# A change to a kernel

A Trainium2 kernel in Tile for eight cores. Each change is traced through the code before it is run; then its result is given, and at the end why.

## The inputs

From the reference program:

~~~python
D_MODEL = 1024
BATCH = 1
SEQ = 1024
DEPTH = 1
CHUNK = 64
Q_BLOCK = 128
EPS = 1e-6
DIFF_HEADS = 8
DIFF_DH = 64
DIFF_W = DIFF_HEADS * 2 * DIFF_DH
CH_HEADS = 8
CH_DH = 64
CH_W = CH_HEADS * CH_DH
CH_LEFT = 8
REL_CLIP = 128
PEER_HEADS = 8
PEER_NKEYS = 128
PEER_NEXP = PEER_NKEYS * PEER_NKEYS
PEER_DKEY = 128
PEER_TOPK = 16
PEER_BLOCK = 128
IN_SIZES = (DIFF_W, DIFF_W, DIFF_W, CH_W, CH_W, CH_W, D_MODEL, D_MODEL)
IN_COLS = sum(IN_SIZES)
IN_SPLITS = tuple(int(s) for s in np.cumsum(IN_SIZES)[:-1])
kernel_name = "hybrid_diffattn_chunkattn_peer"
_drawn_inputs = setup_float32
def setup_float32(seed: int = 0) -> dict:
    key = jax.random.key(0)
    ks = jax.random.split(key, 20)
    n = jax.random.normal
    f32 = jnp.float32
    L, D = DEPTH, D_MODEL
    return {
        "x": n(ks[0], (BATCH, SEQ, D), f32),
        "norm1_w": 1.0 + 0.02 * n(ks[1], (L, D), f32),
        "w_in": n(ks[2], (L, D, IN_COLS), f32) * D ** -0.5,
        "b_gate": 0.01 * n(ks[3], (L, 2 * D), f32),
        "diff_lq1": 0.1 * n(ks[4], (L, DIFF_DH), f32),
        "diff_lk1": 0.1 * n(ks[5], (L, DIFF_DH), f32),
        "diff_lq2": 0.1 * n(ks[6], (L, DIFF_DH), f32),
        "diff_lk2": 0.1 * n(ks[7], (L, DIFF_DH), f32),
        "diff_subln_w": 1.0 + 0.02 * n(ks[8], (L, 2 * DIFF_DH), f32),
        "chunk_rel_bias": 0.1 * n(ks[9], (L, CH_HEADS, 2 * REL_CLIP + 1), f32),
        "w_branch_diff": n(ks[10], (L, DIFF_W, D), f32) * DIFF_W ** -0.5,
        "w_branch_chunk": n(ks[11], (L, CH_W, D), f32) * CH_W ** -0.5,
        "w_out": n(ks[12], (L, D, D), f32) * D ** -0.5,
        "norm2_w": 1.0 + 0.02 * n(ks[13], (L, D), f32),
        "peer_wq": n(ks[14], (L, D, PEER_HEADS * PEER_DKEY), f32) * D ** -0.5,
        "peer_keys": n(ks[15], (L, PEER_HEADS, 2, PEER_NKEYS, PEER_DKEY // 2), f32) * (PEER_DKEY // 2) ** -0.5,
        "peer_u": n(ks[16], (L, PEER_NEXP, D), f32) * D ** -0.5,
        "peer_v": n(ks[17], (L, PEER_NEXP, D), f32) * D ** -0.5,
        "final_norm_w": 1.0 + 0.02 * n(ks[18], (D,), f32),
    }
def setup_float32(seed=0):
    import zlib
    import numpy as np
    out = dict(_drawn_inputs(seed))
    spreads = {}
    factors = {'norm1_w': 3.607,
     'b_gate': 8.0,
     'diff_lk1': 4.352,
     'diff_lq2': 4.58,
     'diff_subln_w': 6.741,
     'chunk_rel_bias': 8.0,
     'norm2_w': 8.0,
     'peer_wq': 4.093,
     'peer_keys': 4.087,
     'peer_u': 4.519,
     'peer_v': 4.069,
     'final_norm_w': 2.907}
    for name, (base, spread) in spreads.items():
        noise = np.random.default_rng([zlib.crc32(name.encode()), seed]).standard_normal(out[name].shape)
        drawn = base * np.exp(spread * noise) if base else spread * noise
        out[name] = __import__('jax').numpy.asarray(drawn.astype(out[name].dtype))
    for name, factor in factors.items():
        out[name] = (out[name] * factor).astype(out[name].dtype)
    return out
def setup_inputs():
    return {k: jnp.asarray(v).astype(jnp.bfloat16) for k, v in setup_float32(0).items()}
~~~

## The kernel

This version passes the check below. Parts that the changes do not touch are left out, as marked.

~~~python
import numpy as np
import ml_dtypes
# ... lines 3 to 9 stand in the diff
GROUPS = [list(range(8))]
NEG = -1e30
EPS = 1e-6
LAM_INIT = 0.2
def input_shard_spec():
    return {}
def _tables():
    k = np.arange(1024)
    pos = np.zeros((8, 2, 1024), np.float32)
    cor = np.zeros((8, 128, 128), np.float32)
    q = np.arange(128)[:, None]
    kk = np.arange(128)[None, :]
    for h in range(8):
        sl = 2.0 ** -(h + 1)
        pos[h, 0] = sl * (k // 32 * 32)
        pos[h, 1] = sl * (k % 32)
        cor[h] = np.where(kk // 64 > q // 64, NEG, np.where(kk > q, -2.0 * sl * (kk - q), 0.0))
    m4 = np.where((q >= 64) & (kk < 64), NEG, 0.0)
# ... lines 28 to 143 stand in the diff
    nc = tc.nc
    pid = nc.partition_id()
    x, w_in = ins["x"][0], ins["w_in"][0]
    out = outs[0][0]
    pos_np, cor_np, msk_np = _tables()
    pos_d = nc.inline_tensor(pos_np, name="c_pos")
    cor_d = nc.inline_tensor(cor_np, name="c_cor")
    msk_d = nc.inline_tensor(msk_np, name="c_msk")
    tab = np.array([(a << 4) | b for a, b in PAIRS], np.int32)
    tab_d = nc.inline_tensor(np.ascontiguousarray(np.broadcast_to(tab, (128, 50))), name="c_tab")
    tn_d = nc.dram_tensor("toep", [128, 768], BF)
    LIMIT = 207 * 1024
    with tc.sbuf_pool(name="mem", bufs=1) as mem, tc.psum_pool(name="ps", bufs=1) as pp:
# ... lines 157 to 166 left out
        for nm, kb, ph in BIG:
            reserved[nm] = find(int(kb * 1024), ph)
        def T(shape, dtype, name, ph):
            size = int(np.prod(shape[1:])) * (2 if dtype in (BF, F16) else 4)
            size = (size + 31) // 32 * 32
            off = reserved[name] if name in reserved else find(size, ph)
            return mem.tile(list(shape), dtype, name=name, offset=off)
        rots = {}
        def R(shape, dtype, name, bufs, ph):
            if name not in rots:
                rots[name] = [0, [T(shape, dtype, f"{name}_{i}", ph) for i in range(bufs)]]
            rots[name][0] += 1
            return rots[name][1][rots[name][0] % bufs]
        def ps2(name="s2"):
            return pp.tile([128, 1024], F32, name=name, tag="s2", bufs=2)
        def ps1(shape=(128, 512), dtype=F32, name="t1"):
# ... lines 183 to 198 stand in the diff
        junk = T([128, 1024], BF, "junk", (0, 6))
        iof = T([128, 128], F32, "iof", (0, 0))
        nc.gpsimd.iota(iof[:], pattern=[[1, 128]], base=0, channel_multiplier=0, allow_small_or_imprecise_dtypes=True)
        iop = T([128, 1], F32, "iop", (0, 0))
        nc.gpsimd.iota(iop[:], pattern=[[1, 1]], base=0, channel_multiplier=1, allow_small_or_imprecise_dtypes=True)
        iot = T([128, 128], I32, "iot", (0, 3))
        nc.gpsimd.iota(iot[:], pattern=[[1, 128]], base=0, channel_multiplier=0)
        idb = T([128, 128], BF, "idb", (0, 6))
        nc.vector.tensor_scalar(out=idb[:], in0=iof[:], scalar1=iop[:], scalar2=None, op0=ALU.is_equal)
        idh = T([128, 128], F16, "idh", (0, 6))
        nc.vector.tensor_copy(out=idh[:], in_=idb[:])
        idf = T([128, 128], F32, "idf", (0, 6))
        nc.vector.tensor_copy(out=idf[:], in_=idb[:])
        onef = T([128, 128], F32, "onef", (0, 1.5))
# ... lines 213 to 221 stand in the diff
        n1r = T([8, 128], BF, "n1r", (0, 0))
        nc.sync.dma_start(out=n1r[:], in_=ins["norm1_w"][0].rearrange("(a p) -> a p", p=128))
        def load_w(j):
            c0, wd = [None, (1024, 128), (3072, 64), (3584, 64)][j]
# ... lines 226 to 280 stand in the diff
        tabi = T([128, 50], I32, "tabi", (0, 3))
        nc.sync.dma_start(out=tabi[:], in_=tab_d[:])
        Wg3 = wv3[:, :, 4608:6656]
# ... lines 284 to 291 stand in the diff
            nc.vector.tensor_scalar(out=tmp, in0=ss, scalar1=1.0 / n, scalar2=EPS, op0=ALU.mult, op1=ALU.add)
            nc.gpsimd.tensor_tensor(out=dst, in0=tmp, in1=mhalf[:, 0:dst.shape[1]], op=ALU.pow)
        w1p = ps1([128, 8], BF, "w1p")
        nc.tensor.transpose(w1p[:], n1r[:], idb[0:8, 0:8])
        w1c = T([128, 8], F32, "w1c", (0, 2))
        nc.vector.tensor_copy(out=w1c[:], in_=w1p[:])
        ss = T([128, 9], F32, "ss", (0, 2))
        rs = T([128, 9], F32, "rs", (0, 2))
        rt = T([128, 9], F32, "rt", (0, 0))
        rsb = T([128, 1024], F32, "rsb", (0, 0.5))
# ... lines 302 to 312 stand in the diff
            rp = ps2("rp")[:, 0:512]
            for i in range(4):
                dg = R([128, 128], F32, "dg", 2, (0, 0))
                nc.vector.tensor_scalar(out=dg[:], in0=idf[:], scalar1=rs[:, hf * 4 + i:hf * 4 + i + 1], scalar2=None, op0=ALU.mult)
                nc.tensor.matmul(rp[:, i * 128:(i + 1) * 128], lhsT=onef[:], rhs=dg[:], start=True, stop=True)
            nc.scalar.copy(out=rsb[:, hf * 512:(hf + 1) * 512], in_=rp)
        L, H = slice(0, 64), slice(64, 128)
        def project(col, hf, ps):
            store_qk(col, hf, project_mm(col, hf, ps))
# ... lines 322 to 362 stand in the diff
                nc.tensor.matmul(pv[:], lhsT=xT[:, d, i * 128:(i + 1) * 128], rhs=Wv[:, d, :], start=d == 0, stop=d == 7)
# ... lines 364 to 379 stand in the diff
            square_x(i)
        nc.scalar.activation(out=junk[:], in_=xo[:], func=AF.Square, accum_out=ss[:, 8:9])
        spread_rs(1)
        rsqrt_mean(rs[:, 8:9], ss[:, 8:9], 1024.0, rt[:, 8:9])
        lp = T([128, 2, 64], F32, "lp", (0, 1))
        ld = T([128, 2], F32, "ld", (0, 1))
        lam = T([128, 1], F32, "lam", (0, 1))
        for i in range(2):
            nc.vector.tensor_tensor(out=lp[:, i, :], in0=lamv[:, 2 * i, :], in1=lamv[:, 2 * i + 1, :], op=ALU.mult)
        nc.vector.reduce_sum(out=ld[:], in_=lp[:], axis=AX.X)
        le = T([128, 2], F32, "le", (0, 1))
        nc.scalar.activation(out=le[:], in_=ld[:], func=AF.Exp)
        nc.vector.tensor_tensor(out=lam[:], in0=le[:, 1:2], in1=le[:, 0:1], op=ALU.subtract)
        nc.vector.tensor_scalar(out=lam[:], in0=lam[:], scalar1=-LAM_INIT, scalar2=None, op0=ALU.add)
        cc = relr[:, 256:257]
        nc.vector.tensor_tensor(out=BT[:, 4, :], in0=T0[:], in1=msk[:, 1, :], op=ALU.add)
        nc.vector.tensor_tensor(out=BT[:, 0, :], in0=msk[:, 0, :], in1=cc.broadcast_to([128, 128]), op=ALU.add)
        nc.vector.tensor_copy(out=BT[:, 1:3, :], in_=cc.unsqueeze(2).broadcast_to([128, 2, 128]))
        cp = ps1([128, 24], BF, "cp")
        nc.tensor.transpose(cp[:], colr[0:24, :], idb[0:24, 0:24])
        colc = T([128, 24], F32, "colc", (0, 2))
        nc.vector.tensor_scalar(out=colc[:, 0:16], in0=cp[:, 0:16], scalar1=0.5, scalar2=None, op0=ALU.mult)
        nc.vector.tensor_copy(out=colc[:, 16:24], in_=cp[:, 16:24])
        osd = T([128, 8, 128], F16, "osd", (0.4, 2))
        osc = T([128, 8, 64], F16, "osc", (0.4, 2))
        ofd = T([128, 8, 128], F32, "ofd", (0.4, 1))
# ... lines 406 to 411 left out
        def softmax_T(s, n, qb, j):
            nb = n // 128
            nc.vector.reduce_max(out=mx[:, qb, j:j + 1], in_=s[:, 0:n], axis=AX.X, negate=True)
            p = R([128, 1024], F16, "p", 2, (0.4, 1))
            nc.scalar.activation(out=p[:, 0:n], in_=s[:, 0:n], func=AF.Exp, bias=mx[:, qb, j:j + 1], accum_out=zz[:, qb, j:j + 1])
            nc.vector.reciprocal(out=zr[:, qb, j:j + 1], in_=zz[:, qb, j:j + 1])
            pt = ps1([128, 8, 128], F16, "pt")
            for b in range(nb):
                nc.tensor.transpose(pt[:, b, :], p[:, b * 128:(b + 1) * 128], idh[:])
            pT = R([128, 8, 128], F16, "pT", 2, (0.4, 1))
            if (qb + j) % 2 == 0:
                nc.scalar.copy(out=pT[:, 0:nb, :], in_=pt[:, 0:nb, :])
# ... lines 424 to 426 left out
        def attend(qb):
            qs = slice(qb * 128, (qb + 1) * 128)
            n = (qb + 1) * 128
            po = ps1([128, 320], F32, "po")
            for j in range(2):
                s = ps2()
# ... lines 433 to 440 stand in the diff
                for b in range(qb + 1):
                    nc.tensor.matmul(po[:, j * 128:(j + 1) * 128], lhsT=pT[:, b, :], rhs=Vt[:, b, 0:128], start=b == 0, stop=b == qb)
            b0 = max(0, qb - 4)
            nb = qb + 1 - b0
            n = nb * 128
# ... lines 446 to 453 stand in the diff
            for b in range(nb):
                nc.tensor.matmul(po[:, 256:320], lhsT=pT[:, b, :], rhs=Vt[:, b0 + b, 128:192], start=b == 0, stop=b == nb - 1)
            t1 = R([128, 128], F32, "t1", 2, (0.4, 1))
            nc.vector.tensor_scalar(out=t1[:], in0=po[:, 0:128], scalar1=zr[:, qb, 0:1], scalar2=None, op0=ALU.mult)
            t2 = R([128, 128], F32, "t2", 2, (0.4, 1))
            nc.vector.tensor_scalar(out=t2[:], in0=po[:, 128:256], scalar1=zr[:, qb, 1:2], scalar2=lam[:], op0=ALU.mult, op1=ALU.mult)
            nc.vector.tensor_tensor(out=ofd[:, qb, :], in0=t1[:], in1=t2[:], op=ALU.add)
            nc.scalar.activation(out=junk[:, 0:128], in_=ofd[:, qb, :], func=AF.Square, accum_out=oss[:, qb:qb + 1])
            rsqrt_mean(ors[:, qb:qb + 1], oss[:, qb:qb + 1], 128.0, ort[:, qb:qb + 1])
# ... lines 463 to 472 stand in the diff
            values(i, psf)
        for qb in range(4, 8):
            attend(qb)
        with tc.manual_schedule(engines={mybir.EngineType.PE}):
            ord_ = T([128, 8, 128], F16, "ord", (0.6, 2))
            orc = T([128, 8, 64], F16, "orc", (0.6, 2))
# ... lines 479 to 482 left out
            with tc.collective(replica_groups=GROUPS, shared_outs=[ord_[:], orc[:]], sems=2) as cl:
                i0 = cl.remote_dma_broadcast_einops(orc[:], osc[:], remote_sem=cl.sems[0], rearrange="R p S f -> S p R f")
                i1 = cl.remote_dma_broadcast_einops(ord_[:], osd[:], remote_sem=cl.sems[1], rearrange="R p S f -> S p R f")
                cl.wait_inc(cl.sems[0], i0, acquire=[orc[:]])
                cl.wait_inc(cl.sems[1], i1, acquire=[ord_[:]])
            wbd = T([128, 8, 1024], BF, "wbd", (0.6, 2))
            wbc = T([128, 4, 1024], BF, "wbc", (0.6, 2))
            wot = T([128, 8, 1024], BF, "wot", (0.6, 2))
            wq = T([128, 8, 1024], BF, "wq", (0.6, 3))
            nc.sync.dma_start(out=wbd[:], in_=ins["w_branch_diff"][0].rearrange("(a p) c -> p a c", p=128))
            nc.sync.dma_start(out=wbc[:], in_=ins["w_branch_chunk"][0].rearrange("(a p) c -> p a c", p=128))
            nc.sync.dma_start(out=wot[:], in_=ins["w_out"][0].rearrange("(a p) c -> p a c", p=128))
            nc.sync.dma_start(out=wq[:], in_=ins["peer_wq"][0].rearrange("(a p) c -> p a c", p=128))
            w1x = w1c[:].unsqueeze(2)
            rpo = psf([128, 128], F32, "rpo")
            dgo = T([128, 128], F32, "dgo", (0.6, 1.5))
            nc.gpsimd.tensor_scalar(out=dgo[:], in0=idf[:], scalar1=rs[:, 8:9], scalar2=None, op0=ALU.mult)
            nc.tensor.matmul(rpo[:], lhsT=onef[:], rhs=dgo[:], start=True, stop=True)
            xw = T([128, 8, 128], F32, "xw", (0.6, 1.5))
            nc.gpsimd.tensor_tensor(out=xw[:], in0=xoT[:], in1=w1x.broadcast_to([128, 8, 128]), op=ALU.mult)
            xgT = T([128, 8, 128], F16, "xgT", (0.6, 2))
            nc.vector.tensor_tensor(out=xgT[:], in0=xw[:], in1=rpo[:].unsqueeze(1).broadcast_to([128, 8, 128]), op=ALU.mult)
            gt = T([128, 16, 128], F16, "gt", (0.6, 2))
            def gate(c4):
                pg = (psf if c4 < 2 else ps1)([128, 4, 128], F32, "pg")
                for i in range(4):
                    c = c4 * 4 + i
                    for d in range(8):
                        nc.tensor.matmul(pg[:, i, :], lhsT=Wg[:, d, c * 128:(c + 1) * 128], rhs=xgT[:, d, :], start=d == 0, stop=d == 7)
                for i in range(4):
                    c = c4 * 4 + i
                    nc.scalar.activation(out=gt[:, c, :], in_=pg[:, i, :], func=AF.Tanh, scale=0.5, bias=colc[:, c:c + 1])
            KBD = T([128, 8, 256], BF, "KBD", (0.6, 3))
            nc.gpsimd.memset(KBD[:], 0.0)
# ... lines 517 to 519 left out
            nc.vector.tensor_copy(out=KBD[0:64, :, 0:128], in_=tk[0:64, :, :])
            nc.vector.tensor_copy(out=KBD[64:128, :, 128:256], in_=tk[64:128, :, :])
            for c4 in range(4):
                gate(c4)
            odT = T([128, 8, 128], F16, "odT", (2, 2))
            ocT = T([128, 4, 128], F16, "ocT", (2, 2))
            tp = ps1([128, 4, 128], F16, "tpc")
            for h in range(4):
                nc.tensor.transpose(tp[:, h, :], orc[:, 2 * h:2 * h + 2, :].rearrange("p a b -> p (a b)"), idh[:])
            nc.scalar.copy(out=ocT[:], in_=tp[:])
            tp = ps1([128, 8, 128], F16, "tpo")
            for h in range(8):
                nc.tensor.transpose(tp[:, h, :], ord_[:, h, :], idh[:])
            nc.vector.tensor_copy(out=odT[:], in_=tp[:])
            mgT = T([128, 8, 128], F16, "mgT", (2, 2))
            for c4 in range(2):
                pd = ps1([128, 4, 128], F32, "pd")
                for i in range(4):
                    cs = slice((c4 * 4 + i) * 128, (c4 * 4 + i + 1) * 128)
                    for h in range(8):
                        nc.tensor.matmul(pd[:, i, :], lhsT=wbd[:, h, cs], rhs=odT[:, h, :], start=h == 0, stop=h == 7)
                pc = ps1([128, 4, 128], F32, "pc")
                for i in range(4):
                    cs = slice((c4 * 4 + i) * 128, (c4 * 4 + i + 1) * 128)
                    for h in range(4):
                        nc.tensor.matmul(pc[:, i, :], lhsT=wbc[:, h, cs], rhs=ocT[:, h, :], start=h == 0, stop=h == 3)
                c8 = slice(c4 * 4, c4 * 4 + 4)
                m1 = R([128, 4, 128], F32, "m1", 2, (2, 2))
                m2 = R([128, 4, 128], F32, "m2", 2, (2, 2))
# ... lines 549 to 555 stand in the diff
            h1w = T([128, 8, 128], F32, "h1w", (2, 2))
            sq = T([128, 8, 128], BF, "sq", (2, 2))
            h1h = T([128, 8, 128], F16, "h1h", (2, 3))
            pss = ps1([128, 128], F32, "pss")
            pst = psf([128, 1], F32, "pst")
            for c4 in range(2):
                c8 = slice(c4 * 4, c4 * 4 + 4)
                pw = ps1([128, 4, 128], F32, "pw")
                for i in range(4):
                    cs = slice((c4 * 4 + i) * 128, (c4 * 4 + i + 1) * 128)
                    for d in range(8):
                        nc.tensor.matmul(pw[:, i, :], lhsT=wot[:, d, cs], rhs=mgT[:, d, :], start=d == 0, stop=d == 7)
                nc.vector.scalar_tensor_tensor(out=h1T[:, c8, :], in0=pw[:], scalar=0.5, in1=xoT[:, c8, :], op0=ALU.mult, op1=ALU.add)
                nc.scalar.activation(out=sq[:, c8, :], in_=h1T[:, c8, :], func=AF.Square)
                nc.vector.tensor_tensor(out=h1w[:, c8, :], in0=h1T[:, c8, :], in1=colc[:, 16 + c4 * 4:20 + c4 * 4].unsqueeze(2).broadcast_to([128, 4, 128]), op=ALU.mult)
                nc.scalar.copy(out=h1h[:, c8, :], in_=h1w[:, c8, :])
            for i in range(8):
                nc.tensor.matmul(pss[:], lhsT=oneb[:], rhs=sq[:, i, :], start=i == 0, stop=i == 7)
            for i in range(8):
# ... lines 575 to 582 stand in the diff
            x2A = [T([128, 8, 8, 64], F16, f"x2A{i}", (1.6, 5)) for i in range(2)]
            with tc.collective(replica_groups=GROUPS, shared_outs=[x2A[0][:], x2A[1][:]], sems=2) as cl:
                incs = []
                for i in range(2):
                    ts_ = slice(i * 64, (i + 1) * 64)
                    nc.vector.reciprocal(out=rq[:, ts_], in_=rq[:, ts_])
                    nc.vector.tensor_tensor(out=x2T[:, i, :, :], in0=h1w[:, :, ts_], in1=rq[:, ts_].unsqueeze(1).broadcast_to([128, 8, 64]), op=ALU.mult)
                    incs.append(cl.remote_dma_broadcast_einops(x2A[i][:].rearrange("p r a b -> p r (a b)"), x2T[:, i, :, :].rearrange("p a b -> p (a b)"),
                                                               remote_sem=cl.sems[i], repeat="R p f -> S p R f"))
                for i in range(2):
                    cl.wait_inc(cl.sems[i], incs[i], acquire=[x2A[i][:]])
            hR = T([128, 8, 128], F32, "hR", (1.6, 3.9))
            exchange(hR[:], h1T[:], rearrange="R p S f -> S p R f")
            hg = [T([128, 2, 8, 128], BF, f"hg{i}", (3, 6)) for i in range(8)]
            phs = {}
            def hidden(lo, hi):
                for u in range(lo, hi):
                    e, hf = u // 2, u % 2
# ... lines 601 to 607 stand in the diff
        with tc.manual_schedule(engines={mybir.EngineType.PE, mybir.EngineType.Activation}):
            qT = T([128, 8, 128], F16, "qT", (3, 3))
            for hh in range(2):
                pq = ps1(name="pqq")
                for i in range(4):
                    h = hh * 4 + i
                    for d in range(8):
                        nc.tensor.matmul(pq[:, i * 128:(i + 1) * 128], lhsT=wq[:, d, h * 128:(h + 1) * 128], rhs=h1h[:, d, :], start=d == 0, stop=d == 7)
                nc.scalar.copy(out=qT[:, hh * 4:hh * 4 + 4, :].rearrange("p a b -> p (a b)"), in_=pq[:])
            ioX = T([128, 128, 16], BF, "ioX", (3, 4.9))
            nc.gpsimd.iota(ioX[:], pattern=[[1, 128], [0, 16]], base=0, channel_multiplier=0, allow_small_or_imprecise_dtypes=True)
            ioA = T([128, 16, 128], BF, "ioA", (3, 3.9))
            nc.gpsimd.iota(ioA[:], pattern=[[1, 16], [0, 128]], base=0, channel_multiplier=0, allow_small_or_imprecise_dtypes=True)
            sk = T([128, 8, 256], I32, "sk", (3, 3.9))
            for hh in range(4):
                sp = ps1([128, 512], F32, "sp")
                for i in range(2):
                    nc.tensor.matmul(sp[:, i * 256:(i + 1) * 256], lhsT=qT[:, hh * 2 + i, :], rhs=KBD[:, hh * 2 + i, :], start=True, stop=True)
                nc.vector.scalar_tensor_tensor(
                    out=sk[:, hh * 2:hh * 2 + 2, :].rearrange("p h (f n) -> p (h f) n", n=128),
                    in0=sp[:].bitcast(I32).rearrange("p (g n) -> p g n", n=128), scalar=-128,
                    in1=iot[:].unsqueeze(1).broadcast_to([128, 4, 128]), op0=ALU.bitwise_and, op1=ALU.bitwise_or)
            skf = sk[:].bitcast(F32)
            top = T([128, 2, 8, 16], F32, "top", (3, 3.9))
            for h in range(8):
                for f in range(2):
                    src = skf[:, h, f * 128:(f + 1) * 128]
                    nc.vector.max(out=top[:, f, h, 0:8], in_=src)
                    rp_ = R([128, 128], F32, "mrep", 4, (3, 3.9))
# ... lines 637 to 640 left out
            c0 = 0
            for a in range(5):
                w = 16 // (a + 1)
                nc.vector.tensor_tensor(out=cand[:, :, c0:c0 + w], in0=v1[:, :, a:a + 1].broadcast_to([128, 8, w]), in1=v2[:, :, 0:w], op=ALU.add)
                c0 += w
            nc.vector.tensor_tensor(out=cand[:, :, c0:c0 + 6].rearrange("p h (a b) -> p h a b", b=2),
                                    in0=v1[:, :, 5:8].unsqueeze(3).broadcast_to([128, 8, 3, 2]),
                                    in1=v2[:, :, 0:2].unsqueeze(2).broadcast_to([128, 8, 3, 2]), op=ALU.add)
            c0 += 6
            nc.vector.tensor_tensor(out=cand[:, :, c0:c0 + 8], in0=v1[:, :, 8:16], in1=v2[:, :, 0:1].broadcast_to([128, 8, 8]), op=ALU.add)
            ci = cand[:].bitcast(I32)
            nc.vector.scalar_tensor_tensor(out=ci, in0=ci, scalar=-256, in1=tabi[:].unsqueeze(1).broadcast_to([128, 8, 50]),
                                           op0=ALU.bitwise_and, op1=ALU.bitwise_or)
            tv = T([128, 8, 16], F32, "tv", (3, 3.9))
            for h in range(8):
                nc.vector.max(out=tv[:, h, 0:8], in_=cand[:, h, :])
                rp_ = R([128, 50], F32, "mrep2", 4, (3, 3.9))
# ... lines 658 to 660 left out
            hRt = T([128, 8, 128], F32, "hRt", (3, 6))
            for k in range(2):
                pr = ps1([128, 4, 128], F32, "pr")
                for i in range(4):
                    nc.tensor.matmul(pr[:, i, :], lhsT=hR[:, 4 * k + i, :], rhs=idf[:], start=True, stop=True)
# ... lines 666 to 717 left out
        with tc.manual_schedule(engines={mybir.EngineType.PE, mybir.EngineType.Activation, mybir.EngineType.DVE}):
# ... lines 719 to 758 left out
            def columns(r, dh):
                cs = slice(dh * 512, (dh + 1) * 512)
# ... lines 761 to 800 left out
~~~

## The check

Each version is built for the chip and then run in the instruction-level simulator with its race detector on. The run must end, and the outputs must be finite and agree with the reference within bounds. A version can fail by a data race, a semaphore race, a deadlock, NaN or inf, wrong values, a read of memory that it has not written, or a refusal by the build. The simulator fills memory that was never written with NaN and refuses most reads of bytes that still belong to an earlier tile. Tile gives a tile its slot at its first write; tiles of one tag take their slots in the order in which the code first writes them, while other ready work may be reordered; a deadlock over slots is found when the kernel is built.

## Change 1, to the kernel above

~~~diff
--- before.py
+++ after.py
@@ -3,7 +3,7 @@
 import concourse.bass as bass
 from concourse import mybir
 DT = mybir.dt
-BF, F16, F32, I32 = DT.bfloat16, DT.float16, DT.float32, DT.int32
+BF, F16, F32, I32, FR = DT.bfloat16, DT.float16, DT.float32, DT.int32, DT.float32r
 ALU = mybir.AluOpType
 AF = mybir.ActivationFunctionType
 AX = mybir.AxisListType
@@ -28,116 +28,113 @@
     m0 = np.where((q < 64) & (kk >= 64), NEG, 0.0)
     msk = np.stack([m4, m0], 1)
     b = lambda a: np.ascontiguousarray(a.astype(ml_dtypes.bfloat16))
-    return b(pos), b(cor), b(msk)
+    return pos, b(cor), b(msk)
 BIG = [
     ('Wg', 32, (0, 2)),
-    ('Gr3', 8, (4, 6)),
+    ('xT', 16, (0, 0.5)),
+    ('xR', 16, (0, 0.5)),
+    ('wbd', 16, (0.6, 2)),
+    ('wot', 16, (0.6, 2)),
+    ('wq', 16, (0.6, 3)),
+    ('Wf', 12, (0, 0.5)),
+    ('X', 8, (0, 0)),
+    ('sx', 8, (0, 0)),
+    ('uT0', 8, (0.2, 5)),
+    ('uT1', 8, (0.2, 5)),
+    ('uT2', 8, (0.2, 5)),
+    ('uT3', 8, (0.2, 5)),
     ('wbc', 8, (0.6, 2)),
+    ('x2A0', 8, (1.6, 5)),
+    ('x2A1', 8, (1.6, 5)),
+    ('sk', 8, (3, 3.9)),
+    ('V0', 8, (4, 6)),
+    ('V1', 8, (4, 6)),
     ('V2', 8, (4, 6)),
-    ('x2A1', 8, (1.6, 5)),
-    ('wot', 16, (0.6, 2)),
-    ('wbd', 16, (0.6, 2)),
-    ('hg7', 4, (3, 6)),
-    ('uT', 32, (0, 5)),
-    ('X', 16, (0, 0)),
-    ('Gr1', 8, (4, 6)),
-    ('junk', 2, (0, 6)),
-    ('hg4', 4, (3, 6)),
-    ('xT', 16, (0, 0.5)),
-    ('hg1', 4, (3, 6)),
-    ('hRt', 4, (3, 6)),
     ('V3', 8, (4, 6)),
-    ('wq', 16, (0.6, 3)),
+    ('Gs0', 8, (4, 5)),
     ('Gs1', 8, (4, 5)),
     ('Gr0', 8, (4, 6)),
+    ('Gr1', 8, (4, 6)),
+    ('Gr2', 8, (4, 6)),
+    ('Gr3', 8, (4, 6)),
+    ('Wraw', 6, (0, 0)),
+    ('q_0', 4, (0, 1)),
+    ('k_0', 4, (0, 1)),
+    ('q_1', 4, (0, 1)),
+    ('k_1', 4, (0, 1)),
+    ('qc', 4, (0, 1)),
+    ('kc', 4, (0, 1)),
+    ('rsb', 4, (0, 0.5)),
+    ('ofd', 4, (0.4, 1)),
+    ('xw', 4, (0.6, 1.5)),
     ('gt', 4, (0.6, 2)),
-    ('Gs0', 8, (4, 5)),
+    ('KBD', 4, (0.6, 3)),
+    ('h1T', 4, (2, 3)),
+    ('h1w', 4, (2, 2)),
+    ('hR', 4, (1.6, 3.9)),
+    ('hg0', 4, (3, 6)),
+    ('hg1', 4, (3, 6)),
     ('hg2', 4, (3, 6)),
-    ('V0', 8, (4, 6)),
-    ('h1T', 4, (2, 3)),
-    ('hR', 4, (1.6, 3.9)),
+    ('hg3', 4, (3, 6)),
+    ('hg4', 4, (3, 6)),
+    ('hg5', 4, (3, 6)),
+    ('hg6', 4, (3, 6)),
+    ('hg7', 4, (3, 6)),
+    ('ioX', 4, (3, 4.9)),
+    ('ioA', 4, (3, 3.9)),
+    ('hRt', 4, (3, 6)),
+    ('eq0', 4, (3, 3.9)),
+    ('eq1', 4, (3, 3.9)),
     ('At_0', 4, (4, 4.9)),
-    ('Gr2', 8, (4, 6)),
+    ('At_1', 4, (4, 4.9)),
+    ('Bt_0', 4, (4, 4.9)),
+    ('Bt_1', 4, (4, 4.9)),
+    ('Wvr', 3, (0, 0)),
+    ('Wv', 3, (0, 0.5)),
     ('Vt', 3, (0, 1)),
-    ('V1', 8, (4, 6)),
+    ('ya0', 2.03125, (5.5, 6)),
+    ('ya1', 2.03125, (5.5, 6)),
+    ('ya2', 2.03125, (5.5, 6)),
+    ('ya3', 2.03125, (5.5, 6)),
+    ('ya4', 2.03125, (5.5, 6)),
+    ('ya5', 2.03125, (5.5, 6)),
+    ('ya6', 2.03125, (5.5, 6)),
+    ('ya7', 2.03125, (5.5, 6)),
+    ('junk', 2, (0, 6)),
+    ('xo', 2, (0, 0)),
+    ('xoT', 2, (0, 2)),
     ('keyr', 2, (0, 2)),
-    ('rsb', 4, (0, 0.5)),
-    ('KBD', 4, (0.6, 3)),
-    ('eq0', 4, (3, 3.9)),
-    ('Bt_1', 4, (4, 4.9)),
-    ('xw', 4, (0.6, 1.5)),
-    ('hg3', 4, (3, 6)),
-    ('sk', 8, (3, 3.9)),
-    ('Wlo', 6, (0, 0.5)),
-    ('ofd', 4, (0.4, 1)),
-    ('Wv', 3, (0, 0.5)),
-    ('Whi', 6, (0, 0.5)),
-    ('ioX', 4, (3, 4.9)),
-    ('hg6', 4, (3, 6)),
-    ('x2A0', 8, (1.6, 5)),
+    ('osd', 2, (0.4, 2)),
+    ('p_0', 2, (0.4, 1)),
+    ('p_1', 2, (0.4, 1)),
+    ('pT_0', 2, (0.4, 1)),
+    ('pT_1', 2, (0.4, 1)),
+    ('ord', 2, (0.6, 2)),
+    ('xgT', 2, (0.6, 2)),
+    ('odT', 2, (2, 2)),
+    ('mgT', 2, (2, 2)),
+    ('m1_0', 2, (2, 2)),
+    ('m1_1', 2, (2, 2)),
+    ('m2_0', 2, (2, 2)),
+    ('m2_1', 2, (2, 2)),
+    ('sq', 2, (2, 2)),
+    ('h1h', 2, (2, 3)),
+    ('x2T', 2, (2, 3)),
+    ('qT', 2, (3, 3)),
+    ('Or0', 2, (5.5, 6)),
+    ('Or1', 2, (5.5, 6)),
     ('Or2', 2, (5.5, 6)),
-    ('ioA', 4, (3, 3.9)),
-    ('eq1', 4, (3, 3.9)),
-    ('kc1', 2, (0, 1)),
-    ('qc1', 2, (0, 1)),
-    ('k2_0', 2, (0, 1)),
-    ('q1_0', 2, (0, 1)),
-    ('xoT', 2, (0, 2)),
-    ('ya6', 2.03125, (5.5, 6)),
-    ('h1w', 4, (2, 2)),
+    ('Or3', 2, (5.5, 6)),
     ('Or4', 2, (5.5, 6)),
-    ('At_1', 4, (4, 4.9)),
-    ('pT_0', 2, (0.4, 1)),
-    ('xgT', 2, (0.6, 2)),
-    ('pT_1', 2, (0.4, 1)),
-    ('ya0', 2.03125, (5.5, 6)),
-    ('Wraw', 6, (0, 0)),
-    ('qcl', 2, (0, 1)),
-    ('Wvr', 3, (0, 0)),
-    ('k1_0', 2, (0, 1)),
-    ('tf_1', 2, (0, 0.5)),
-    ('ya5', 2.03125, (5.5, 6)),
-    ('x2T', 2, (2, 3)),
-    ('ya2', 2.03125, (5.5, 6)),
-    ('odT', 2, (2, 2)),
+    ('Or5', 2, (5.5, 6)),
+    ('Or6', 2, (5.5, 6)),
+    ('Or7', 2, (5.5, 6)),
+    ('Ob_0', 2, (6, 6)),
+    ('Ob_1', 2, (6, 6)),
+    ('Ob_2', 2, (6, 6)),
     ('yo_0', 2, (6, 6)),
-    ('m1_0', 2, (2, 2)),
-    ('hg5', 4, (3, 6)),
-    ('Bt_0', 4, (4, 4.9)),
-    ('Ob_1', 2, (6, 6)),
-    ('hg0', 4, (3, 6)),
-    ('h1h', 2, (2, 3)),
-    ('Or7', 2, (5.5, 6)),
-    ('Or1', 2, (5.5, 6)),
-    ('mgT', 2, (2, 2)),
-    ('qT', 2, (3, 3)),
-    ('m2_1', 2, (2, 2)),
-    ('Or6', 2, (5.5, 6)),
-    ('ord', 2, (0.6, 2)),
-    ('Or3', 2, (5.5, 6)),
-    ('Or5', 2, (5.5, 6)),
-    ('xo', 2, (0, 0)),
-    ('k1_1', 2, (0, 1)),
-    ('p_0', 2, (0.4, 1)),
-    ('ya3', 2.03125, (5.5, 6)),
-    ('ya1', 2.03125, (5.5, 6)),
-    ('m2_0', 2, (2, 2)),
-    ('p_1', 2, (0.4, 1)),
     ('yo_1', 2, (6, 6)),
-    ('ya7', 2.03125, (5.5, 6)),
-    ('osd', 2, (0.4, 2)),
-    ('sq', 2, (2, 2)),
-    ('q1_1', 2, (0, 1)),
-    ('tf_0', 2, (0, 0.5)),
-    ('q2_1', 2, (0, 1)),
-    ('Ob_0', 2, (6, 6)),
     ('yo_2', 2, (6, 6)),
-    ('ya4', 2.03125, (5.5, 6)),
-    ('k2_1', 2, (0, 1)),
-    ('Or0', 2, (5.5, 6)),
-    ('q2_0', 2, (0, 1)),
-    ('m1_1', 2, (2, 2)),
-    ('Ob_2', 2, (6, 6)),
 ]
 PAIRS = [(a, b) for a in range(16) for b in range(16 // (a + 1))]
 def kernel(tc, ins, outs):
@@ -183,16 +180,18 @@
             return pp.tile(list(shape), dtype, name=name, tag="t1", bufs=3)
         def psf(shape=(128, 512), dtype=F32, name="f"):
             return pp.tile(list(shape), dtype, name=name, tag="f", bufs=1)
-        uT = T([128, 8, 2048], BF, "uT", (0, 5))
         Wg = T([128, 8, 2048], BF, "Wg", (0, 2))
-        X = T([128, 8, 1024], BF, "X", (0, 0))
+        X = T([128, 4, 1024], BF, "X", (0, 0))
+        sx = T([128, 8, 512], BF, "sx", (0, 0))
         xT = T([128, 8, 1024], BF, "xT", (0, 0.5))
         Wraw = T([128, 8, 384], BF, "Wraw", (0, 0))
-        Whi = T([128, 8, 384], BF, "Whi", (0, 0.5))
-        Wlo = T([128, 8, 384], BF, "Wlo", (0, 0.5))
+        Wf = T([128, 8, 384], FR, "Wf", (0, 0.5))
+        xR = T([128, 8, 512], FR, "xR", (0, 0.5))
         QK = {}
-        for nm in (["q1_0", "q2_0", "k1_0", "k2_0", "q1_1", "q2_1", "k1_1", "k2_1", "qc1", "qcl", "kc1"]):
-            QK[nm] = T([128, 1024], BF, nm, (0, 1))
+        for nm in ("q_0", "k_0", "q_1", "k_1"):
+            QK[nm] = T([128, 1024], FR, nm, (0, 1))
+        for nm in ("qc", "kc"):
+            QK[nm] = T([64, 1024], FR, nm, (0, 1))
         Wvr = T([128, 8, 192], BF, "Wvr", (0, 0))
         Wv = T([128, 8, 192], F16, "Wv", (0, 0.5))
         Vt = T([128, 8, 192], F16, "Vt", (0, 1))
@@ -213,9 +212,10 @@
         nc.gpsimd.memset(onef[:], 1.0)
         oneb = T([128, 128], BF, "oneb", (0, 2))
         nc.gpsimd.memset(oneb[:], 1.0)
-        qs2 = T([128, 1], F32, "qs2", (0, 1))
-        nc.gpsimd.memset(qs2[0:64, :], 0.125)
-        nc.gpsimd.memset(qs2[64:128, :], 1.0)
+        epsc = T([128, 1], F32, "epsc", (0, 2))
+        nc.gpsimd.memset(epsc[:], EPS)
+        warm = T([128, 1], F32, "warm", (0, 2))
+        nc.scalar.activation(out=warm[:], in_=epsc[:], func=AF.Sqrt)
         mhalf = T([128, 16], F32, "mhalf", (0, 6))
         nc.gpsimd.memset(mhalf[:], -0.5)
         wv3 = w_in.rearrange("(a p) c -> p a c", p=128)
@@ -226,55 +226,53 @@
             d0 = [0, 128, 256, 320][j]
             nc.sync.dma_start(out=Wraw[:, :, d0:d0 + wd], in_=wv3[:, :, bass.ds(pid * wd + c0, wd)])
         def load_x(i):
-            nc.sync.dma_start(out=X[:, i, :], in_=x[i * 128:(i + 1) * 128, :])
+            nc.sync.dma_start(out=X[:, i - 4, :], in_=x[i * 128:(i + 1) * 128, :])
         def load_xT(t0, t1):
             nc.sync.dma_start_transpose(out=xT[:, :, t0:t1], in_=x[t0:t1, :])
-        load_xT(0, 128)
+        relr = T([128, 257], BF, "relr", (0, 1))
+        ext = T([128, 512], BF, "ext", (0, 0))
+        cor = T([128, 128], BF, "cor", (0, 1))
+        msk = T([128, 2, 128], BF, "msk", (0, 1))
+        lamv = T([128, 4, 64], BF, "lamv", (0, 1))
+        posf = pos_d[:].rearrange("h r k -> (h r) k")
+        for nm, p0 in (("k_0", 64), ("k_1", 0)):
+            nc.gpsimd.memset(QK[nm][p0:p0 + 64, :].bitcast(F32), 0.0)
+        for nm, p0 in (("q_0", 64), ("q_1", 0)):
+            nc.gpsimd.memset(QK[nm][p0:p0 + 64, :].bitcast(F32), 1.0)
         for i in range(2):
             nc.sync.dma_start(out=Wraw[:, 4 * i:4 * i + 4, 0:128], in_=wv3[:, 4 * i:4 * i + 4, bass.ds(pid * 128, 128)])
+        load_xT(0, 128)
         load_xT(128, 256)
         load_xT(256, 512)
         load_w(1)
+        nc.sync.dma_start(out=relr[:], in_=ins["chunk_rel_bias"][0][bass.ds(pid, 1), :].broadcast_to([128, 257]))
+        for nm, p0 in (("k_0", 64), ("k_1", 0)):
+            nc.sync.dma_start(out=QK[nm][p0:p0 + 2, :].bitcast(F32), in_=posf[bass.ds(pid * 2, 2), :])
+        nc.sync.dma_start(out=cor[:], in_=cor_d[:].rearrange("h q k -> (h q) k")[bass.ds(pid * 128, 128), :])
         load_w(2)
         load_w(3)
-        for i in range(4):
-            load_x(i)
         nc.sync.dma_start(out=Wvr[:, :, 0:128], in_=wv3[:, :, bass.ds(pid * 128 + 2048, 128)])
         nc.sync.dma_start(out=Wvr[:, :, 128:192], in_=wv3[:, :, bass.ds(pid * 64 + 4096, 64)])
+        nc.gpsimd.tensor_copy(out=ext[:, 0:127], in_=relr[:, 256:257].broadcast_to([128, 127]))
+        nc.gpsimd.tensor_copy(out=ext[:, 127:384], in_=relr[:, ::-1])
+        nc.gpsimd.tensor_copy(out=ext[:, 384:512], in_=relr[:, 0:1].broadcast_to([128, 128]))
+        nc.sync.dma_start(out=msk[:], in_=msk_d[:])
+        for i, nm in enumerate(["diff_lq1", "diff_lk1", "diff_lq2", "diff_lk2"]):
+            nc.sync.dma_start(out=lamv[:, i, :], in_=ins[nm][0:1, :].broadcast_to([128, 64]))
         load_xT(512, 1024)
+        nc.sync.dma_start(out=tn_d[:, 0:512], in_=ext[:])
         for i in range(4, 8):
             load_x(i)
-        relr = T([128, 257], BF, "relr", (0, 1))
-        nc.sync.dma_start(out=relr[:], in_=ins["chunk_rel_bias"][0][bass.ds(pid, 1), :].broadcast_to([128, 257]))
-        posf = pos_d[:].rearrange("h r k -> (h r) k")
-        for nm, p0 in (("k2_0", 64), ("k2_1", 0)):
-            nc.gpsimd.memset(QK[nm][p0:p0 + 64, :], 0.0)
-        for nm, p0 in (("q2_0", 64), ("q2_1", 0)):
-            nc.gpsimd.memset(QK[nm][p0:p0 + 64, :], 1.0)
-        for nm, p0 in (("k2_0", 64), ("k2_1", 0)):
-            nc.sync.dma_start(out=QK[nm][p0:p0 + 2, :], in_=posf[bass.ds(pid * 2, 2), :])
-        cor = T([128, 128], BF, "cor", (0, 1))
-        nc.sync.dma_start(out=cor[:], in_=cor_d[:].rearrange("h q k -> (h q) k")[bass.ds(pid * 128, 128), :])
-        msk = T([128, 2, 128], BF, "msk", (0, 1))
-        nc.sync.dma_start(out=msk[:], in_=msk_d[:])
-        lamv = T([128, 4, 64], BF, "lamv", (0, 1))
-        for i, nm in enumerate(["diff_lq1", "diff_lk1", "diff_lq2", "diff_lk2"]):
-            nc.sync.dma_start(out=lamv[:, i, :], in_=ins[nm][0:1, :].broadcast_to([128, 64]))
+        BT = T([128, 5, 128], BF, "BT", (0, 1))
+        T0 = T([128, 128], BF, "T0", (0, 1))
+        nc.sync.dma_start(out=T0[:], in_=bass.AP(tn_d, 255, [[767, 128], [1, 128]]))
+        nc.sync.dma_start(out=BT[:, 3, :], in_=bass.AP(tn_d, 127, [[767, 128], [1, 128]]))
         subw = T([128, 128], BF, "subw", (0, 1))
         nc.sync.dma_start(out=subw[:], in_=ins["diff_subln_w"][0:1, :].broadcast_to([128, 128]))
-        ext = T([128, 512], BF, "ext", (0, 0))
-        nc.vector.tensor_copy(out=ext[:, 0:127], in_=relr[:, 256:257].broadcast_to([128, 127]))
-        nc.vector.tensor_copy(out=ext[:, 127:384], in_=relr[:, ::-1])
-        nc.vector.tensor_copy(out=ext[:, 384:512], in_=relr[:, 0:1].broadcast_to([128, 128]))
-        nc.sync.dma_start(out=tn_d[:, 0:512], in_=ext[:])
         xo = T([128, 1024], BF, "xo", (0, 0))
         nc.sync.dma_start(out=xo[:], in_=x[bass.ds(pid * 128, 128), :])
         xoT = T([128, 8, 128], BF, "xoT", (0, 2))
         nc.sync.dma_start_transpose(out=xoT[:], in_=x[bass.ds(pid * 128, 128), :])
-        BT = T([128, 5, 128], BF, "BT", (0, 1))
-        T0 = T([128, 128], BF, "T0", (0, 1))
-        nc.sync.dma_start(out=T0[:], in_=bass.AP(tn_d, 255, [[767, 128], [1, 128]]))
-        nc.sync.dma_start(out=BT[:, 3, :], in_=bass.AP(tn_d, 127, [[767, 128], [1, 128]]))
         colr = T([32, 128], BF, "colr", (0, 2))
         nc.sync.dma_start(out=colr[0:16, :], in_=ins["b_gate"][0].rearrange("(a p) -> a p", p=128))
         nc.sync.dma_start(out=colr[16:24, :], in_=ins["norm2_w"][0].rearrange("(a p) -> a p", p=128))
@@ -284,8 +282,6 @@
         for i in range(4):
             nc.sync.dma_start(out=Wg[:, 2 * i:2 * i + 2, :], in_=Wg3[:, 2 * i:2 * i + 2, :])
         v3 = ins["peer_v"][0].rearrange("(c p) d -> p c d", p=128)
-        for i in range(4):
-            nc.sync.dma_start_transpose(out=uT[:, :, i * 512:(i + 1) * 512], in_=ins["peer_u"][0][bass.ds(pid * 2048 + i * 512, 512), :])
         keyr = T([128, 8, 2, 64], BF, "keyr", (0, 2))
         nc.sync.dma_start(out=keyr[:], in_=ins["peer_keys"][0].rearrange("h f n d -> n h f d"))
         def rsqrt_mean(dst, ss, n, tmp):
@@ -302,11 +298,9 @@
         def split_w(col):
             cs = slice(col * 128, (col + 1) * 128)
             for d in range(8):
-                nc.scalar.activation(out=Whi[:, d, cs], in_=Wraw[:, d, cs], func=AF.Copy, scale=w1c[:, d:d + 1])
-                nc.vector.scalar_tensor_tensor(out=Wlo[:, d, cs], in0=Wraw[:, d, cs], scalar=w1c[:, d:d + 1], in1=Whi[:, d, cs],
-                                               op0=ALU.mult, op1=ALU.subtract)
+                nc.scalar.activation(out=Wf[:, d, cs], in_=Wraw[:, d, cs], func=AF.Copy, scale=w1c[:, d:d + 1])
         def square_x(i):
-            nc.scalar.activation(out=junk[:], in_=X[:, i, :], func=AF.Square, accum_out=ss[:, i:i + 1])
+            nc.scalar.activation(out=junk[:], in_=X[:, i - 4, :], func=AF.Square, accum_out=ss[:, i:i + 1])
         def spread_rs(hf):
             sl = slice(hf * 4, hf * 4 + 4)
             rsqrt_mean(rs[:, sl], ss[:, sl], 1024.0, rt[:, sl])
@@ -322,41 +316,22 @@
         def project_mm(col, hf, ps):
             sl = slice(hf * 512, (hf + 1) * 512)
             pq = ps(name="pq")
-            for t0, step in ((0, 128), (128, 128), (256, 256)) if col == 0 and hf == 0 else ((0, 512),):
+            for t0, step in ((0, 256), (256, 256)) if col == 0 and hf == 0 else ((0, 512),):
                 for d in range(8):
-                    for k, W in enumerate((Whi, Wlo)):
-                        nc.tensor.matmul(pq[:, t0:t0 + step], lhsT=W[:, d, col * 128:(col + 1) * 128], rhs=xT[:, d, hf * 512 + t0:hf * 512 + t0 + step],
-                                         start=(d == 0 and k == 0), stop=(d == 7 and k == 1))
+                    nc.tensor.matmul(pq[:, t0:t0 + step], lhsT=Wf[:, d, col * 128:(col + 1) * 128], rhs=xR[:, d, t0:t0 + step],
+                                     start=d == 0, stop=d == 7)
             return pq
         def store_qk(col, hf, pq):
             sl = slice(hf * 512, (hf + 1) * 512)
-            tf = R([128, 512], F32, "tf", 2, (0, 0.5))
-            sc = (0.125, None, qs2[:, 0:1])[col]
-            if sc is None:
-                nc.vector.tensor_tensor(out=tf[:], in0=pq[:], in1=rsb[:, sl], op=ALU.mult)
+            if col == 0:
+                for j, nat in enumerate((L, H)):
+                    nc.vector.scalar_tensor_tensor(out=QK[f"q_{j}"][nat, sl], in0=pq[nat, :], scalar=0.125, in1=rsb[nat, sl], op0=ALU.mult, op1=ALU.mult)
+            elif col == 1:
+                for j, nat in enumerate((L, H)):
+                    nc.vector.tensor_tensor(out=QK[f"k_{j}"][nat, sl], in0=pq[nat, :], in1=rsb[nat, sl], op=ALU.mult)
             else:
-                nc.vector.scalar_tensor_tensor(out=tf[:], in0=pq[:], scalar=sc, in1=rsb[:, sl], op0=ALU.mult, op1=ALU.mult)
-            if col == 0:
-                for j, (nat, oth) in enumerate(((L, H), (H, L))):
-                    a, b = QK[f"q1_{j}"], QK[f"q2_{j}"]
-                    nc.scalar.copy(out=a[nat, sl], in_=tf[nat, :])
-                    (nc.gpsimd if hf or j else nc.vector).tensor_tensor(out=b[nat, sl], in0=tf[nat, :], in1=a[nat, sl], op=ALU.subtract)
-                    nc.vector.tensor_copy(out=a[oth, sl], in_=a[nat, sl])
-            elif col == 1:
-                for j, (nat, oth) in enumerate(((L, H), (H, L))):
-                    a, b = QK[f"k1_{j}"], QK[f"k2_{j}"]
-                    nc.scalar.copy(out=a[nat, sl], in_=tf[nat, :])
-                    nc.vector.tensor_copy(out=b[nat, sl], in_=a[nat, sl])
-                    nc.vector.tensor_tensor(out=a[oth, sl], in0=tf[nat, :], in1=a[nat, sl], op=ALU.subtract)
-            else:
-                qc1, qcl, kc1 = QK["qc1"], QK["qcl"], QK["kc1"]
-                nc.scalar.copy(out=qc1[L, sl], in_=tf[L, :])
-                nc.gpsimd.tensor_tensor(out=qcl[L, sl], in0=tf[L, :], in1=qc1[L, sl], op=ALU.subtract)
-                nc.vector.tensor_copy(out=qc1[H, sl], in_=qc1[L, sl])
-                kh = R([128, 512], BF, "kh", 2, (0, 0.5))
-                nc.scalar.copy(out=kh[H, :], in_=tf[H, :])
-                nc.vector.tensor_copy(out=kc1[L, sl], in_=kh[H, :])
-                (nc.gpsimd if hf else nc.vector).tensor_tensor(out=kc1[H, sl], in0=tf[H, :], in1=kh[H, :], op=ALU.subtract)
+                nc.vector.scalar_tensor_tensor(out=QK["qc"][:, sl], in0=pq[L, :], scalar=0.125, in1=rsb[L, sl], op0=ALU.mult, op1=ALU.mult)
+                nc.vector.tensor_tensor(out=QK["kc"][:, sl], in0=pq[H, :], in1=rsb[H, sl], op=ALU.mult)
         def values(i, ps):
             pv = ps([128, 192], F32, "pv")
             for d in range(8):
@@ -364,16 +339,30 @@
             nc.vector.tensor_scalar(out=Vt[:, i, :], in0=pv[:], scalar1=rs[:, i:i + 1], scalar2=None, op0=ALU.mult)
         with tc.manual_schedule(engines={mybir.EngineType.PE, mybir.EngineType.Activation, mybir.EngineType.DVE, mybir.EngineType.Pool}):
             split_w(0)
-            split_w(1)
-            split_w(2)
-            for i in range(4):
-                square_x(i)
-            pqs = [project_mm(col, 0, ps1) for col in range(3)]
-            spread_rs(0)
+            pieces = ((0, 128), (128, 256), (256, 512))
+            for a, b in pieces:
+                nc.vector.tensor_copy(out=xR[:, :, a:b], in_=xT[:, :, a:b])
+                nc.scalar.activation(out=sx[:, :, a:b], in_=xT[:, :, a:b], func=AF.Square)
+            for col in (1, 2):
+                for d in range(8):
+                    cs = slice(col * 128, (col + 1) * 128)
+                    nc.vector.tensor_scalar(out=Wf[:, d, cs], in0=Wraw[:, d, cs], scalar1=w1c[:, d:d + 1], scalar2=None, op0=ALU.mult)
+            pqs = [project_mm(0, 0, ps1)]
+            rp = ps2("rp")[:, 0:512]
+            for d in range(8):
+                nc.tensor.matmul(rp, lhsT=oneb[:], rhs=sx[:, d, :], start=d == 0, stop=d == 7)
+            nc.scalar.activation(out=rsb[:, 0:512], in_=rp, func=AF.Sqrt, scale=1.0 / 1024, bias=epsc[:])
+            nc.vector.reciprocal(out=rsb[:, 0:512], in_=rsb[:, 0:512])
             for d in range(8):
                 nc.gpsimd.tensor_scalar(out=Wv[:, d, :], in0=Wvr[:, d, :], scalar1=w1c[:, d:d + 1], scalar2=None, op0=ALU.mult)
-            for col in range(3):
-                store_qk(col, 0, pqs[col])
+            pqs += [project_mm(col, 0, ps1) for col in (1, 2)]
+            prs = ps2("prs")[:, 0:4]
+            for i in range(4):
+                nc.tensor.matmul(prs[:, i:i + 1], lhsT=rsb[0:1, i * 128:(i + 1) * 128], rhs=onef[0:1, 0:1], start=True, stop=True)
+            store_qk(0, 0, pqs[0])
+            nc.vector.tensor_copy(out=rs[:, 0:4], in_=prs)
+            store_qk(1, 0, pqs[1])
+            store_qk(2, 0, pqs[2])
             for i in range(4):
                 values(i, ps1)
         for i in range(4, 8):
@@ -433,8 +422,7 @@
                 for c0 in range(0, n, 512):
                     c1 = min(c0 + 512, n)
                     last = c1 == n
-                    nc.tensor.matmul(s[:, c0:c1], lhsT=QK[f"q1_{j}"][:, qs], rhs=QK[f"k1_{j}"][:, c0:c1], start=True, stop=False)
-                    nc.tensor.matmul(s[:, c0:c1], lhsT=QK[f"q2_{j}"][:, qs], rhs=QK[f"k2_{j}"][:, c0:c1], start=False, stop=not last)
+                    nc.tensor.matmul(s[:, c0:c1], lhsT=QK[f"q_{j}"][:, qs], rhs=QK[f"k_{j}"][:, c0:c1], start=True, stop=not last)
                     if last:
                         nc.tensor.matmul(s[:, n - 128:n], lhsT=idb[:], rhs=cor[:], start=False, stop=True)
                 pT = softmax_T(s, n, qb, j)
@@ -446,8 +434,7 @@
             s = ps2()
             for c0 in range(0, n, 512):
                 c1 = min(c0 + 512, n)
-                nc.tensor.matmul(s[:, c0:c1], lhsT=QK["qc1"][:, qs], rhs=QK["kc1"][:, b0 * 128 + c0:b0 * 128 + c1], start=True, stop=False)
-                nc.tensor.matmul(s[:, c0:c1], lhsT=QK["qcl"][0:64, qs], rhs=QK["kc1"][0:64, b0 * 128 + c0:b0 * 128 + c1], start=False, stop=False)
+                nc.tensor.matmul(s[:, c0:c1], lhsT=QK["qc"][:, qs], rhs=QK["kc"][:, b0 * 128 + c0:b0 * 128 + c1], start=True, stop=False)
                 bt = BT[:].rearrange("p a b -> p (a b)")[:, 640 - n + c0:640 - n + c1]
                 nc.tensor.matmul(s[:, c0:c1], lhsT=idb[:], rhs=bt, start=False, stop=True)
             pT = softmax_T(s, n, qb, 2)
@@ -463,10 +450,15 @@
             nc.vector.tensor_scalar(out=osc[:, qb, :], in0=po[:, 256:320], scalar1=zr[:, qb, 2:3], scalar2=None, op0=ALU.mult)
             nc.vector.scalar_tensor_tensor(out=osd[:, qb, :], in0=ofd[:, qb, :], scalar=ors[:, qb:qb + 1], in1=subw8[:],
                                            op0=ALU.mult, op1=ALU.mult)
+        uT = [T([128, 8, 512], BF, f"uT{i}", (0.2, 5)) for i in range(4)]
+        for i in range(4):
+            nc.sync.dma_start_transpose(out=uT[i][:], in_=ins["peer_u"][0][bass.ds(pid * 2048 + i * 512, 512), :])
         subw8 = T([128, 128], F32, "subw8", (0, 1))
         nc.gpsimd.tensor_scalar(out=subw8[:], in0=subw[:], scalar1=1.0 - LAM_INIT, scalar2=None, op0=ALU.mult)
         for qb in range(4):
             attend(qb)
+        for i in range(4):
+            nc.gpsimd.tensor_copy(out=xR[:, 2 * i:2 * i + 2, :], in_=xT[:, 2 * i:2 * i + 2, 512:1024])
         for col in range(3):
             project(col, 1, psf)
         for i in range(4, 8):
@@ -549,7 +541,6 @@
                 nc.vector.scalar_tensor_tensor(out=m1[:], in0=gt[:, c8, :], scalar=1.0, in1=pd[:], op0=ALU.add, op1=ALU.mult)
                 nc.vector.scalar_tensor_tensor(out=m2[:], in0=gt[:, 8 + c4 * 4:12 + c4 * 4, :], scalar=1.0, in1=pc[:], op0=ALU.add, op1=ALU.mult)
                 nc.vector.tensor_tensor(out=mgT[:, c8, :], in0=m1[:], in1=m2[:], op=ALU.add)
-            warm = T([128, 1], F32, "warm", (0.6, 2))
             nc.scalar.activation(out=warm[:], in_=gt[:, 15, 0:1], func=AF.Square)
             nc.scalar.activation(out=warm[:], in_=warm[:], func=AF.Sqrt)
             h1T = T([128, 8, 128], F32, "h1T", (2, 3))
@@ -575,8 +566,6 @@
                 nc.tensor.matmul(pst[:], lhsT=sq[:, i, :], rhs=oneb[:, 0:1], start=i == 0, stop=i == 7)
             rst = T([128, 2], F32, "rst", (2, 3.9))
             rsqrt_mean(rst[:, 0:1], pst[:], 1024.0, rst[:, 1:2])
-            epsc = T([128, 1], F32, "epsc", (0.6, 2))
-            nc.gpsimd.memset(epsc[:], EPS)
             rq = T([128, 128], F32, "rq", (2, 2))
             nc.scalar.activation(out=rq[:], in_=pss[:], func=AF.Sqrt, scale=1.0 / 1024, bias=epsc[:])
             x2T = T([128, 2, 8, 64], F16, "x2T", (2, 3))
@@ -601,7 +590,7 @@
                     if hf == 0:
                         phs[e] = ps2("ph")
                     for d in range(8):
-                        nc.tensor.matmul(phs[e][:, hf * 512:(hf + 1) * 512], lhsT=uT[:, d, e * 128:(e + 1) * 128], rhs=x2A[hf][:, :, d, :], start=d == 0, stop=d == 7)
+                        nc.tensor.matmul(phs[e][:, hf * 512:(hf + 1) * 512], lhsT=uT[e // 4][:, d, (e % 4) * 128:(e % 4 + 1) * 128], rhs=x2A[hf][:, :, d, :], start=d == 0, stop=d == 7)
                     if hf == 1:
                         nc.scalar.activation(out=hg[e // 2][:, e % 2, :, :].rearrange("p r (a t) -> p a r t", a=2),
                                              in_=phs[e][:].rearrange("p (a r t) -> p a r t", a=2, r=8), func=AF.Gelu)
~~~

### Trace

1. The diff, in order.
 - Header: adds `FR`. `_tables` returns `pos` in float32.
 - `BIG`: new names, sizes and lifetimes.
 - Tiles: `uT` moves out and is split in four, `X` has 4 blocks, `sx`, `Wf` and `xR` are new, and eleven bf16 QK tiles become six FR tiles.
 - `epsc` and `warm` move to the top; `qs2` goes.
 - Loads are reordered; `ext` copies move from the vector engine to gpsimd; `load_x(0..3)` goes.
 - `split_w`, `square_x`, `project_mm`, `store_qk` and the first-half norm are rewritten.
 - `attend`: one FR matmul replaces each pair.
 - `xR` is refilled for half 1; `hidden` indexes `uT[e // 4]`.

2. `X` is `[128, 4, 1024]`, indexed by `i - 4`. `load_x` is called only with `for i in range(4, 8)`, slots 0 to 3. `square_x` is now called only in the second loop, also 4 to 7. `ss[:, 0:4]` is no longer written. Who reads it? Only `spread_rs(0)` did, and it is removed; `spread_rs(1)` reads 4:8 and the last norm 8:9. Closed.

3. First-half norm. `sx` holds squares of `xT` in pieces 0:128, 128:256 and 256:512, covering all 512 columns, written before `matmul(rp, lhsT=oneb[:], rhs=sx[:, d, :])`. The ones matrix puts the channel sum of each token in every partition. `Sqrt(scale=1/1024, bias=epsc)` then reciprocal gives `rsb`, equal across partitions, as the old diagonal product did. `prs[:, i]` has K=1: lhsT `rsb[0:1, i*128:(i+1)*128]`, rhs `onef[0:1, 0:1]`, so partition p gets `rsb[0, i*128+p]`, the token that `values(i)` needs. The four matmuls share one bank with `start=True`. Does one clear another? The Trainium skill's PSUM page says `first_mm` clears bits, not data, and each column is a single matmul, so nothing is lost.

4. Precision of `sx` in bf16: independent roundings averaged over 1024 terms, well under a bf16 step in the sum. No concern.

5. Order of the manual engines.
 - Activation: `Wf` column 0, three squares, Sqrt.
 - DVE: three `xR` copies interleaved, `Wf` columns 1 and 2, reciprocal, stores.
 - PE: project 0, `rp`, projects 1 and 2, `prs`, values.
 - Project 0 needs Activation's `Wf` and DVE's `xR`; `rp` needs `sx`; Sqrt needs `rp`; the reciprocal needs Sqrt; `prs` needs the reciprocal. Each edge points to an earlier item of another list, so there is no cycle.

6. PSUM slots. Tag `t1` has 3: `w1p` takes one, then pq0, pq1 and pq2; pq2 reuses `w1p`'s slot, whose reader `w1c` copy came earlier. `values(0)` needs pq0 released by `store_qk(0, 0, ...)`, which waits only on `rsb` and pq0. Tag `s2` has 2: `rp` and `prs`; nothing is held across. No slot deadlock.

7. `project_mm`: steps `((0, 256), (256, 256))` or `((0, 512),)`, rhs `xR[:, d, t0:t0 + step]`, 512 columns. For half 1 `xR` is rewritten from `xT[..., 512:1024]` by gpsimd in four copies of two d-blocks, 0:2 through 6:8, before `project(col, 1, psf)`. The half-0 readers were traced earlier, so Tile orders the overwrite after them. Gpsimd touches only SBUF. Fp32 512 columns is one 2 KiB bank.

8. `store_qk`. `q_0[L]`, `q_1[H]`, `k_0[L]`, `k_1[H]` take their natural halves. The others are memset: k to 0, q to 1. Positions go to `k_0` rows 64:66 and `k_1` rows 0:2, traced after the memset. So `q_0·k_0` gives 64 channels plus pos0 + pos1 plus 62 zeros. Every row of all four tiles has a writer. The float32 `posf` matches `.bitcast(F32)`, so the DMA does not cast, which the Trainium skill's DMA page would allow only from gpsimd. Position values have at most 5 significant bits, exact in any reduced float32r.

9. `kc`: `out=QK["kc"][:, sl], in0=pq[H, :], in1=rsb[H, sl]`. One PSUM input, one SBUF input, both starting at 64, output at 0. The VectorE rule on two SBUF inputs in different quadrants does not apply, and at most one input is PSUM. For columns, 0:64 of column 2 are q and 64:128 are k, as before. Tiles are `[64, 1024]`, so `QK["qc"][:, qs]` is K=64, matching `kc`. Closed.

10. Operand types. Each score matmul has FR on both sides; the `idb`/`cor` matmul is BF on both and accumulates into the same fp32 bank. Its `stop=not last` chain closes with the correction's `stop=True`. Is float32r data written through a float32 bitcast acceptable to the build? The Trainium skill does not say; only the memset and position rows are written so, and their values are simple. This stays a residual risk. Precision: float32r replaces a hi/lo pair that already dropped the lo·lo term; no printed line sets its mantissa, so a loss cannot be shown.

11. Lifetimes. `uT0..3` from 0.2 may lie over (0, 0) tiles. Are any of those used later in the trace? `iof`, `iop`, `n1r`, `Wraw`, `Wvr`, `X`, `sx`, `ext`, `xo`, `dg` and `rt` all see their last use by `rsqrt_mean(rs[:, 8:9], ...)`, before `uT` is made. The last reader of `xR` and `Wf` is `project(2, 1, psf)`, before the 0.6 tiles. `rsb` likewise. `epsc` and `warm` to 2 cover `rq` and the two later `warm` activations, which write before they read.

12. Space near stage 0.6 to 1: `Wg` 32, `wbd`/`wot`/`wq` 48, `wbc` 8, `uT` 32, QK 24, `Vt` 3, `ofd`, `xw`, `gt` and `KBD` 16, and eleven 2 KiB tiles (`xoT`, `junk`, `keyr`, `osd`, `p`, `pT`, `ord`, `xgT`) about 20. That is 183 KiB plus roughly a dozen KiB of small tiles, against 207. QK adds 2 KiB over the old 22; the other large items there are unchanged. Fragmentation depends on `find`, whose lines are left out.

13. DMA queue. `relr` is loaded before `ext`; gpsimd's `ext` copies fill 0:127, 127:384 and 384:512, all 512, before the `tn_d` store. `T0` reads columns 255-p+j, at most 382; `BT[:, 3]` at most 254. All written. Transposes stay on sync, one stream; Tile holds them apart from remote sends.

14. `hidden`: e runs 0 to 15. At e=0 `uT[0]` columns 0:128; e=6 `uT[1]` 256:384; e=15 `uT[3]` 384:512. Transfer i loads expert rows `i*512` onward, so the map agrees.

15. No fault follows from the printed lines. The riskiest new access is the FR QK tiles, half memset and half computed; the bitcast memsets, the position DMA and the two `store_qk` branches together write every row before `attend` reads it. What remains is float32r acceptance and precision, and the allocator. The forecast is a pass.

Verdict before the run: it passes the check (chance of passing: 77 in 100).

### Result

The version passed the check.

## Why change 1 passed

A near version deadlocked:

~~~text
concourse.bass_interp.DeadlockException: Deadlock detected!
Tile ioA_1501 (needed by I-1502, InstIota from kernel.py::609) is waiting for a slot of tag 'offset=8192 bytes=4096 bufs=1 align_bytes=32' of pool 'mem' (bufs=1); live tiles on the bytes of that tag's free slots: Wg_111.
Tile sx_113 (needed by I-233, InstActivation from kernel.py::348) is waiting for a slot of tag 'offset=86016 bytes=8192 bufs=1 align_bytes=32' of pool 'mem' (bufs=1); live tiles on the bytes of that tag's free slots: uT0_107, uT1_108.
[cut]
~~~

From that version to this one:

~~~diff
--- before.py
+++ after.py
@@ -38,10 +38,10 @@
     ('wq', 16, (0.6, 3)),
     ('Wf', 12, (0, 0.5)),
+    ('X', 8, (0, 0)),
+    ('sx', 8, (0, 0)),
     ('uT0', 8, (0.2, 5)),
     ('uT1', 8, (0.2, 5)),
     ('uT2', 8, (0.2, 5)),
     ('uT3', 8, (0.2, 5)),
-    ('X', 8, (0, 0)),
-    ('sx', 8, (0, 0)),
     ('wbc', 8, (0.6, 2)),
     ('x2A0', 8, (1.6, 5)),
@@ -181,5 +181,4 @@
         def psf(shape=(128, 512), dtype=F32, name="f"):
             return pp.tile(list(shape), dtype, name=name, tag="f", bufs=1)
-        uT = [T([128, 8, 512], BF, f"uT{i}", (0.2, 5)) for i in range(4)]
         Wg = T([128, 8, 2048], BF, "Wg", (0, 2))
         X = T([128, 4, 1024], BF, "X", (0, 0))
@@ -284,6 +283,4 @@
             nc.sync.dma_start(out=Wg[:, 2 * i:2 * i + 2, :], in_=Wg3[:, 2 * i:2 * i + 2, :])
         v3 = ins["peer_v"][0].rearrange("(c p) d -> p c d", p=128)
-        for i in range(4):
-            nc.sync.dma_start_transpose(out=uT[i][:], in_=ins["peer_u"][0][bass.ds(pid * 2048 + i * 512, 512), :])
         keyr = T([128, 8, 2, 64], BF, "keyr", (0, 2))
         nc.sync.dma_start(out=keyr[:], in_=ins["peer_keys"][0].rearrange("h f n d -> n h f d"))
@@ -454,4 +451,7 @@
             nc.vector.scalar_tensor_tensor(out=osd[:, qb, :], in0=ofd[:, qb, :], scalar=ors[:, qb:qb + 1], in1=subw8[:],
                                            op0=ALU.mult, op1=ALU.mult)
+        uT = [T([128, 8, 512], BF, f"uT{i}", (0.2, 5)) for i in range(4)]
+        for i in range(4):
+            nc.sync.dma_start_transpose(out=uT[i][:], in_=ins["peer_u"][0][bass.ds(pid * 2048 + i * 512, 512), :])
         subw8 = T([128, 128], F32, "subw8", (0, 1))
         nc.gpsimd.tensor_scalar(out=subw8[:], in0=subw[:], scalar1=1.0 - LAM_INIT, scalar2=None, op0=ALU.mult)
~~~

The code could most easily have broken where `uT0` to `uT3`, with lifetime (0.2, 5), share bytes with tiles of lifetime (0, 0) such as `sx`. The stated rule is that Tile gives a tile its slot at its first write.

In the near version the transposes into `uT[i]` stood among the early loads, traced ahead of the manual block. They took the bytes ahead of `sx`. The message shows the result: `sx_113`, needed by I-233, waits on bytes where `uT0_107, uT1_108` are live.

That slot is freed only after the `hidden` matmuls read `uT`. Those need `x2A`, which depends on attention, hence on `rsb`, which is computed from `sx`. The wait therefore closes on itself. The wait of `ioA_1501` on `Wg_111` is likely downstream, since `Wg` is freed only after `gate`, whose `t1` tiles are first written after those of `attend`, which waits for the stalled norm; its own scale `rs[:, 8:9]` comes from `xo`, not from `sx`.

In the passing version both the `uT` tile calls and the `dma_start_transpose(out=uT[i][:], ...)` loop stand after the manual block and after `def attend`. By then `sx`, `X` and the other (0, 0) tiles have been written and their readers traced, so a `uT` tile that shares their bytes waits for them, and none of them waits for `uT` in turn. The diff also moves `X` and `sx` ahead of `uT0` to `uT3` in `BIG`; with the lines of `find` left out, whether they still share bytes is not shown, but in this order sharing does no harm. The deadlock was found at build, so no program existed.

On a chip. No chip run of this version is shown, and a pass in the simulator leaves that open.

The trace in hindsight. Step 11 decided it: it asked whether `uT` lies over (0, 0) tiles and closed on their last use coming "before `uT` is made", which is the order the near version lacked.

Step 12 is false in one count: "eleven 2 KiB tiles". The names listed are `xoT`, `junk`, `keyr`, `osd`, two `p`, two `pT`, `ord` and `xgT`, which is ten; the 20 KiB and 183 KiB sums stand.

The pass settles for the checker the acceptance and precision of float32r left open in steps 10 and 15, and the fit in step 12. Step 12 rested on `find`, whose lines are left out; step 10 left the float32r mantissa open.

To carry over. When tiles with declared lifetimes share bytes, check that the first write of the later tile, a prefetch DMA included, is traced after the first write and last reader of every earlier tile that may hold those bytes.
